# A change to a kernel

A Trainium2 kernel in raw Bass. Each change is traced through the code before it is run; then its result is given, and at the end why.

## The inputs

From the reference program:

~~~python
D_MODEL = 1024
BATCH = 1
SEQ = 128
DEPTH = 2
DEC_BATCH = 1
DEC_SEQ = 512
PAST_LEN = 128
GRID_W = 64
N_EVEN = (DEPTH + 1) // 2
N_ODD = DEPTH // 2
N_MOD = 6
RMS_EPS = 1e-6
ROPE_THETA = 10000.0
NEG_INF = -1e30
Q_BLOCK = 128
CONV_DIM = 512
CONV_W = 3
HEAD_DIM_B = 64
N_HEADS_B = 8
N_KV_B = 2
WINDOW = 128
BAND_BLOCK = 128
EVEN_IN = 3 * CONV_DIM + (N_HEADS_B + 2 * N_KV_B) * HEAD_DIM_B
EVEN_OUT = CONV_DIM + N_HEADS_B * HEAD_DIM_B
N_HEADS_C = 8
Q_LORA = 384
KV_LORA = 256
NOPE_C = 64
ROPE_C = 32
V_DIM_C = 64
MLA_SCALE = (NOPE_C + ROPE_C) ** -0.5
CHUNK = 128
N_GROUPS_D = 4
GROUP_DIM_D = 128
D_D = N_GROUPS_D * GROUP_DIM_D
ODD_IN = Q_LORA + KV_LORA + ROPE_C + 2 * D_D
ODD_OUT = N_HEADS_C * V_DIM_C + D_D
PEER_HEADS = 8
PEER_DK = 256
N_KEYS = 128
N_EXPERTS = N_KEYS * N_KEYS
PEER_TOPK = 16
PEER_BLOCK = 128
kernel_name = "hybrid_diffusion_prefix_step"
~~~

The reference program's inputs, by name, type and shape:

~~~text
x_prompt: float32 [1, 128, 1024]
x_sample: float32 [1, 512, 1024]
cache_attn_k: float32 [1, 1, 128, 2, 64]
cache_attn_v: float32 [1, 1, 128, 2, 64]
cache_mla_ckv: float32 [1, 1, 128, 256]
cache_mla_krope: float32 [1, 1, 128, 32]
c: float32 [1, 1024]
c_ctx: float32 [1024]
w_mod: float32 [2, 1024, 6144]
b_mod: float32 [2, 6144]
g_norm1: float32 [2, 1024]
g_norm2: float32 [2, 1024]
ev_w_in: float32 [1, 1024, 2304]
ev_conv_w: float32 [1, 3, 512]
ev_sink: float32 [1, 8]
ev_w_out: float32 [1, 1024, 1024]
od_w_in: float32 [1, 1024, 1696]
od_g_qnorm: float32 [1, 384]
od_w_uq: float32 [1, 384, 768]
od_g_kvnorm: float32 [1, 256]
od_w_ukv: float32 [1, 256, 1024]
od_g_sgu: float32 [1, 512]
od_w_spatial: float32 [1, 4, 128, 128]
od_b_spatial: float32 [1, 4, 128]
od_w_out: float32 [1, 1024, 1024]
peer_wq: float32 [2, 1024, 2048]
peer_subkeys: float32 [2, 8, 2, 128, 128]
peer_u: float32 [2, 16384, 1024]
peer_v: float32 [2, 16384, 1024]
g_final: float32 [1024]
~~~

## The kernel

This version passes the check below. Parts that the changes do not touch are left out, as marked.

~~~python
import concourse.bass as bass
from concourse import mybir
from contextlib import ExitStack
P = 128
D, KD = 1024, 8
NP_TOK, NL_TOK = 128, 512
T, NT = 640, 5
HALF = 320
NKEY, PICKS = 128, 128
NH = 8
EPS = 1e-6
SCALE_B, SCALE_C = 64.0 ** -0.5, 96.0 ** -0.5
SPLIT, FOUND = 8, 8
GROUP = 4
# ... lines 15 to 17 left out
    def add(layer, kind, n, made=1, size=1024, together=False):
        first = len(products)
# ... lines 20 to 39 left out
CHUNKS, PRODUCTS = plan()
def slots():
    slot, before, loads, had = [], [], [], {}
# ... lines 43 to 51 left out
SLOT, BEFORE, LOADS = slots()
# ... lines 53 to 56 left out
def build(nc, a):
    F, R, U32, BF = mybir.dt.float32, mybir.dt.float32r, mybir.dt.uint32, mybir.dt.bfloat16
    ALU, ACT, AX = mybir.AluOpType, mybir.ActivationFunctionType, mybir.AxisListType
    ctx = ExitStack()
    with ctx:
# ... lines 62 to 65 left out
        def at(name, shape, off, dt=F):
            return nc.alloc_sbuf_tensor_at(name, shape, dt, offset=off)
        def sb(name, shape, dt=F):
            size = 4
            for n in shape[1:]:
                size *= n
            if dt == BF:
                size //= 2
            off = end[0]
            end[0] += (size + 31) // 32 * 32
# ... lines 76 to 81 stand in the diff
        a_lo = sb("a_lo", [P, KD, T], R)
        w_hi = sb("w_hi", [P, SPLIT, 1024], R)
        w_in = sb("w_in", [P, SPLIT, 1024])
        w_lo = at("w_lo", [P, SPLIT, 1024], end[0] - SPLIT * 4096, R)
        ident = sb("ident", [P, P])
        ones = sb("ones", [P, P])
        iota = sb("iota", [P, P])
        iota_b = sb("iota_b", [P, P], BF)
# ... lines 90 to 94 left out
        mod = sb("mod", [P, 2, 48, 2])
# ... lines 96 to 101 left out
        g_small = sb("g_small", [P, 5])
        stat = sb("stat", [P, 4, 8])
# ... lines 104 to 109 stand in the diff
        picks = at("picks", [P, 3, NT, PICKS], tmp_at)
        a_out_at = end[0]
        a_out = sb("a_out", [P, 2, T])
        work = end[0]
# ... lines 114 to 141 left out
        c_all = at("c_all", [P, 2, D], work + 54272)
        w_mod = at("w_mod", [P, 8, D], work)
        w_mod_b = at("w_mod_b", [P, 2, D], work + 36416)
# ... lines 145 to 152 stand in the diff
        cand = at("cand", [P, NH, 16, 16], work + 40960)
        top_v = at("top_v", [P, 16, 16], work + 49152)
        top_i = at("top_i", [P, 16, 16], work + 50176, U32)
        top_f = at("top_f", [P, 16, 16], work + 51200)
        best = at("best", [P, NH, 16], work + 52224)
# ... lines 158 to 168 stand in the diff
        found = at("found", [P, FOUND, D], work + 16384)
        total = at("total", [P, D], a_out_at)
        unread_v = at("unread_v", [P, D], tmp_at)
        where = at("where", [P, 2, PICKS], work + 45056)
        where_i = at("where_i", [P, 2, PICKS], rope_at, U32)
# ... lines 174 to 181 stand in the diff
        aux = [ctx.enter_context(nc.psum_tensor(f"aux{i}", [P, 2, 512], F)) for i in range(2)]
        const_in = sem("const_in")
        const1_in, cache_in, cache1_in = sem("const1_in"), sem("cache_in"), sem("cache1_in")
        raw_in = [sem(f"raw_in{i}") for i in range(SPLIT)]
        hi_done, lo_done, slot_ready = sem("hi_done"), sem("lo_done"), sem("slot_ready")
# ... lines 187 to 196 left out
        mod_u_in, mod_u_used = [sem(f"mod_u_in{i}") for i in range(4)], sem("mod_u_used")
        mod_v_used, mod_v_sum, c_in = sem("mod_v_used"), sem("mod_v_sum"), sem("c_in")
# ... lines 199 to 209 left out
        lat_norm, lat_hi, lat_lo, kr_ready = sem("lat_norm"), sem("lat_hi"), sem("lat_lo"), sem("kr_ready")
# ... lines 211 to 220 stand in the diff
        hi_v, lo_v, where_ready = sem("hi_v"), sem("lo_v"), sem("where_ready")
# ... lines 222 to 228 left out
        N_CONST, N_CONST1 = 10, 5
# ... lines 230 to 245 stand in the diff
        IN = {l: product_at(l, "in") for l in range(2)}
        DZV = product_at(1, "dzv")
# ... lines 248 to 262 stand in the diff
        SQ = [0, 8, 16, 24, 27, 29, 37]
# ... lines 264 to 280 left out
        def wait(eng, s, value):
            if not isinstance(value, int) or value > 0:
                eng.wait_ge(s, value)
# ... lines 284 to 287 left out
        def input_by_both(l, c):
            return SPLIT_BOTH * l + c - LATE + 1
# ... lines 290 to 301 left out
        def landing(slot, size=1024):
            return w_in[:, slot, 0:size]
# ... lines 304 to 319 left out
        def _(sp):
# ... lines 321 to 336 left out
            for l in range(2):
                for n in range(0 if l else 1, len(CHUNKS)):
                    if CHUNKS[n][0] == l and CHUNKS[n][1] not in ("u", "v"):
# ... lines 340 to 353 left out
                        if l == 0 and n in C_BESIDE:
                            for i in range(*C_BESIDE[n]):
# ... lines 356 to 361 left out
                                sp.dma_start(w_mod_c[:, i % 3], a["w_mod"][0, MODS_C[i]]).then_inc(mod_c_in[i % 3], 16)
                def load_inputs(i, u):
                    if isinstance(i, int) and i == 0:
                        sp.wait_ge(*last_use(BEFORE[UC[l] + u]))
                    else:
# ... lines 367 to 396 stand in the diff
                      .then_inc(raw_in[slot], 16)
# ... lines 398 to 429 stand in the diff
                    load_ag(u, u)
# ... lines 431 to 437 stand in the diff
                        sp.dma_start(w_mod_v[u][:], a["w_mod"][1, MODS_U + u]).then_inc(mod_v_in[u], 16)
                for u in range(GROUP, SPLIT):
                    load_ag(u, u)
                with sp.Fori(1, BODIES) as i:
                    for u in range(SPLIT):
                        load_ag(u + SPLIT * i, u)
                        sp.wait_ge(v_done, NKEY * l - SPLIT + u + 1 + SPLIT * i)
# ... lines 445 to 455 left out
        def _(pool):
# ... lines 457 to 475 left out
            def fetch_row(l, k):
                if PICKS * l + k >= FOUND:
                    pool.wait_ge(added, PICKS * l + k - FOUND + 1)
# ... lines 479 to 481 left out
            def fetch_act(l, k):
                pool.indirect_dma_start(pick_act[:, k:k + 1], None, act_p[l],
                                        bass.IndirectOffsetOnAxis(ap=where_i[:, 1, k:k + 1], axis=0))\
# ... lines 485 to 492 stand in the diff
                    pool.wait_ge(p_st[k], 16 * FOURS // 2 * (l + 1))
                for k in range(PICKS):
                    if k % 4 == 0 and k >= 8:
                        pool.wait_ge(part_ready, 2 * OCTETS * l + k // 4 - 1)
                    if k % 4 == 0:
                        for j in range(k, k + 4):
# ... lines 499 to 509 stand in the diff
            def begin(m):
                pe.wait_ge(lo_done, split_by_pool(PRODUCTS[m][4]))
# ... lines 512 to 683 left out
            def experts(l):
# ... lines 685 to 692 left out
                def prompt_steps(g, first_slot, bank):
# ... lines 694 to 696 left out
                    for k in range(KD):
# ... lines 698 to 701 left out
# ... lines 702 to 709 stand in the diff
                            steps = latent_steps(m0, (c + j) % SPLIT, m0 // 2 + far // 2 * i, split,
                                                 split_value(c + j) + far * i)
# ... lines 712 to 720 stand in the diff
                    return input_by_both(l, c)
# ... lines 722 to 763 stand in the diff
# ... lines 764 to 766 left out
                def chunk_ready(i, u):
                    pe.wait_ge(p_lo, NKEY * l + u + 1 + SPLIT * i)
                    pe.wait_ge(lo_v, value_by_both(l, u) + SPLIT * i)
                def values(i, first=False, past=SPLIT):
                    for u in range(past):
# ... lines 772 to 778 stand in the diff
                            if first and u == 0 and dt == 6:
# ... lines 780 to 906 left out
        def _(act):
# ... lines 908 to 966 left out
            def take_conv(c):
# ... lines 968 to 970 left out
                elif c % 3 == 1:
                    if j:
                        has_taken(act, m - 2)
# ... lines 974 to 980 stand in the diff
# ... lines 981 to 983 left out
                    act.activation(pt_sb[:, v % 2, 0:n], aux[1][:, 0, 0:n], ACT.Copy).then_inc(pt_ready, 1)
                if u >= 4:
                    v = u - 4
                    j, s, b = UNITS0[v]
                    rows = slice(64 * s, 64 * s + 64)
# ... lines 989 to 1028 left out
            def experts(l):
                def activation(slot, m0, made_value, stores, taken_value, c):
                    out = l_out[slot]
                    act.wait_ge(made, made_value)
                    wait(act, a_st[slot], 16 * stores)
                    act.activation(out[:], acc[0][:, m0 % 2, :], ACT.Gelu_apprx_tanh).then_inc(taken[m0 % 2], 1)
                    act.wait_ge(taken[m0 % 2], taken_value)
                    act.dma_start(a["act_s"][l, bass.ds(c, 1), :, P:T].rearrange("o p n -> (o p) n"), out[:])\
                       .then_inc(a_st[slot], 16)
                def prompt(g, k):
                    act.wait_ge(made_p, FOURS * l + g + 1)
                    if not (isinstance(g, int) and g < 2 and l == 0):
                        act.wait_ge(p_st[k], 16 * (FOURS // 2) * l + 8 * (g - k))
# ... lines 1042 to 1111 stand in the diff
                    act.activation(w_hi[:, slot, :], landing(slot), ACT.Copy).then_inc(hi_v, 1)
                def high_p(i, u):
# ... lines 1114 to 1118 left out
                        act.wait_ge(v_done, n - SPLIT + 1)
# ... lines 1120 to 1126 stand in the diff
                high_p(0, 0)
                prompt(FOURS - 1, 1)
# ... lines 1129 to 1139 left out
            def x_complete(l):
                return lambda k: act.wait_ge(v_taken, 16 * l + ADDS.index(("prompt", k)) + 1)
            squares(x, complete=x_complete(0))
# ... lines 1143 to 1148 stand in the diff
                take(m, vv[:, 2 * i:2 * i + n, :], acc[m % 2][:, 0:n, :], ACT.Gelu_apprx_tanh)
# ... lines 1150 to 1210 left out
            for u in range(NUNIT + 2):
                if u >= 2:
                    v = u - 2
                    h, b = divmod(v, NT)
                    n = P if b == 0 else T
# ... lines 1216 to 1221 stand in the diff
                    act.activation(y[rows, h // 2, b * P:(b + 1) * P], flat1[rows, 768:896], ACT.Copy)\
# ... lines 1223 to 1236 left out
        def _(dve):
            steps = [0]
            def note(ins):
                ins.then_inc(dve_step, 1)
                steps[0] += 1
            def settle():
                dve.wait_ge(dve_step, steps[0])
            def step(ins):
                note(ins)
                settle()
# ... lines 1247 to 1289 left out
            def add_bias(l, first=0, past=48):
                step(dve.tensor_tensor(mod[:, l, first:past], mod[:, l, first:past],
                                       b_mod[:, l, first:past].unsqueeze(2).to_broadcast([P, past - first, 2]),
                                       ALU.add))
# ... lines 1294 to 1303 left out
            def gains(n):
                row = (1, 4)[n % 2]
# ... lines 1306 to 1308 left out
            gains(0)
# ... lines 1310 to 1315 stand in the diff
            dve.wait_ge(lo_ready, KD)
# ... lines 1317 to 1384 left out
            def out_and_route(l):
# ... lines 1386 to 1400 left out
                if l == 0:
                    add_bias(0, MODS_C.start, MODS_C.stop)
# ... lines 1403 to 1408 stand in the diff
                    note(dve.tensor_copy(scores[:, 0:4, i, :],
# ... lines 1410 to 1508 stand in the diff
                    dve.tensor_tensor(ag[:, k % 4, 0, :], ag[:, k % 4, 0, :], ag[:, k % 4, 1, :], ALU.mult)\
# ... lines 1510 to 1670 left out
           "iota": np.tile(np.arange(NKEY, dtype=f), (P, 1))}
# ... lines 1672 to 1677 left out
        row, col = (t // 64).astype(f), (t % 64).astype(f)
# ... lines 1679 to 1717 left out
    heads = [np.concatenate([w[:, 1536 + 64 * h:1600 + 64 * h] for h in (j, 4 + j)], axis=1) for j in range(4)]
# ... lines 1719 to 1721 left out
    rows = [w[512 + 64 * h:576 + 64 * h] for j in range(4) for h in (j, 4 + j)]
# ... lines 1723 to 1753 left out
    data = layout({n: _np.asarray(v) for n, v in inputs.items()})
# ... lines 1755 to 1759 left out
    for name, shape in _OUTS.items():
        args[name] = nc.dram_tensor(f"out_{name}", shape, f32, kind="ExternalOutput").ap()
    for name in ("act_s", "gate_s"):
        args[name] = nc.dram_tensor(name, (2, NKEY, P, T), f32, kind="Internal").ap()
# ... lines 1764 to 1771 left out
~~~

## The check

Each version is built for the chip and then run in the instruction-level simulator with its race detector on. The run must end, and the outputs must be finite and agree with the reference within bounds. A version can fail by a data race, a semaphore race, a deadlock, NaN or inf, wrong values, a read of memory that it has not written, or a refusal by the build. The simulator fills memory that was never written with NaN and refuses most reads of bytes that still belong to an earlier tile. The race detector takes semaphore waits and drains, with what follows from them, as order. Queue order serves between TensorE's matmuls and transposes, except in the row-tile case below; on another engine it does not order a compute instruction's write after an earlier compute instruction's read, whatever the distance. It also counts as data races, when nothing orders them, two engines on one PSUM bank and 32-partition quadrant, reads included; two matmuls from different row tiles of one tiling mode into one bank and quadrant; and two Pool instructions in which different Q7 cores both read or both write the same 16 partitions, the cores being counted from each operand's start partition. A wait on an engine's compute instruction covers its earlier compute instructions. Most reads of SBUF or PSUM bytes last written under another tensor's name are refused, padding included.

## Change 1, to the kernel above

~~~diff
--- before.py
+++ after.py
@@ -76,6 +76,7 @@
             return at(name, shape, off, dt)
         def sem(name):
             return ctx.enter_context(nc.semaphore(name))
+        SPOTS = NKEY * P * NL_TOK
         x = sb("x", [P, KD, T])
         act_at = end[0]
         a_hi = sb("a_hi", [P, KD, T], R)
@@ -104,6 +105,7 @@
         ss = sb("ss", [P, 8])
         c_cols = sb("c_cols", [P, KD, 2])
         tok = sb("tok", [P, 1])
+        tokens, asides = sb("tokens", [P, NT - 1]), sb("asides", [P, NT - 1])
         tmp_at = end[0]
         tmp = sb("tmp", [P, 2, T])
         rstd = sb("rstd", [P, T])
@@ -145,8 +147,8 @@
         w_mod_d = [at(f"w_mod_d{i}", [P, D], (work + 49152, tmp_at)[i]) for i in range(2)]
         w_mod_c = at("w_mod_c", [P, 3, D], work + 20480)
         w_mod_v = [at(f"w_mod_v{i}", [P, D], act_at + 32768 + 4096 * i) for i in range(2)]
-        w_mod_u = at("w_mod_u", [P, 4, D], work)
-        unread_u = at("unread_u", [P, 2, D], work + 16384)
+        w_mod_u = at("w_mod_u", [P, 4, D], work + 12288)
+        unread_u = at("unread_u", [P, 2, D], work + 28672)
         unread = at("unread", [P, D], a_out_at)
         scores = at("scores", [P, NT, 16, NKEY], work)
         subk = at("subk", [P, 16, NKEY], work + 40960)
@@ -158,11 +160,12 @@
         place = at("place", [P, NH, 16], work + 52736, U32)
         part_i = at("part_i", [P, NH, 16], work + 53248, U32)
         part_f = at("part_f", [P, NH, 16], work + 53760)
-        gates = [at(f"gates{i}", [P, NKEY, 32], work + 16384 * i) for i in range(2)]
-        one_a = at("one_a", [P, 8, NKEY], work + 32768, BF)
-        one_b = at("one_b", [P, 8, 3, NKEY], work + 34816, BF)
-        picks_t = at("picks_t", [P, 5, T], work + 40960)
-        part_b = at("part_b", [P, T], work + 32768, BF)
+        gate_v = at("gate_v", [P, NT - 1, PICKS], work + 8192)
+        spot_i = at("spot_i", [P, NT - 1, PICKS], work + 10240, U32)
+        spot, repeated = at("spot", [P, PICKS], work + 49152), at("repeated", [P, PICKS], work + 49664)
+        aside, some = at("aside", [P, PICKS], work + 50176), at("some", [P, PICKS], work + 50688)
+        same, same_g = at("same", [P, 16 * 112], work + 40960), at("same_g", [P, 16 * 112], work + 16384)
+        zeros = [at(f"zeros{l}", [P, NL_TOK], work + (34368, 54272)[l]) for l in range(2)]
         ag = at("ag", [P, 4, 2, NL_TOK], work)
         p_his = at("p_his", [P, SPLIT, NL_TOK], act_at, R)
         p_los = at("p_los", [P, SPLIT, NL_TOK], act_at + 16384, R)
@@ -174,8 +177,9 @@
         pick_act = at("pick_act", [P, PICKS], rope_at + 1024)
         part_now = at("part_now", [P, 8], rope_at + 1536)
         p_out = [at("p_out0", [P, 512], mask_at), at("p_out1", [P, 512], rope_at + 2048)]
-        l_out = [at(f"l_out{i}", [P, NL_TOK], (a_out_at, a_out_at + 2048, tmp_at, tmp_at + 2048)[i])
-                 for i in range(4)]
+        l_out = [at(f"l_out{i}", [P, NL_TOK], a_out_at + 2048 * i) for i in range(2)]
+        gate_d = [nc.dram_tensor(f"gate_d{l}", (SPOTS + NL_TOK * PICKS, 1), F, kind="Internal").ap() for l in range(2)]
+        gate_rows = [t[0:SPOTS].rearrange("(c p t) o -> c p (t o)", c=NKEY, p=P) for t in gate_d]
         act_p = [nc.dram_tensor(f"act_p{l}", (NKEY * P * NP_TOK, 1), F, kind="Internal").ap() for l in range(2)]
         act_p_rows = [t.rearrange("(t e) o -> t (e o)", t=NP_TOK) for t in act_p]
         acc = [ctx.enter_context(nc.psum_tensor(f"acc{i}", [P, 2, 512], F)) for i in range(2)]
@@ -211,10 +215,9 @@
         sc_done, sc_read = sem("sc_done"), sem("sc_read")
         subk_in = sem("subk_in")
         shifted, exp_done, picks_ready = sem("shifted"), sem("exp_done"), sem("picks_ready")
-        turned, turned_read = sem("turned"), sem("turned_read")
-        hot_ready, hot_used, gate_read = sem("hot_ready"), sem("hot_used"), sem("gate_read")
-        gates_out = [sem(f"gates_out{i}") for i in range(2)]
-        a_st = [sem(f"a_stored{i}") for i in range(4)]
+        zero_ready, zero_out = sem("zero_ready"), [sem(f"zero_out{l}") for l in range(2)]
+        spots_ready, spots_out = sem("spots_ready"), [sem(f"spots_out{t}") for t in range(NT - 1)]
+        a_st = [sem(f"a_stored{i}") for i in range(2)]
         ag_in = [sem(f"ag_in{i}") for i in range(4)]
         p_made, p_hi, p_lo = sem("p_made"), sem("p_hi"), sem("p_lo")
         v_done, v_taken, v_sum = sem("v_done"), sem("v_taken"), sem("v_sum")
@@ -230,16 +233,17 @@
         BY_DVE = 10
         FIRST_MOD = 16
         MODS_U = 16
-        MODS_AT = range(6 * SPLIT, 7 * SPLIT)
+        MODS_AT = 14 * SPLIT
         MODS_LATE = 8
         MODS_B, MODS_D, MODS_C = range(16, 26), range(26, 32), range(32, 40)
         B_BESIDE, D_BESIDE = range(1, 6), (8, 9, 11, 12, 14, 16)
         C_BESIDE = {25: (0, 5), 26: (5, 6), 27: (6, 7), 28: (7, 8)}
         D_AT = (4, 10, 12, 19, 21, 28)
-        EARLY = 7
-        BRIDGE = GROUP
-        LATE = NKEY // 2
+        LATE = 24
         SPLIT_BOTH = NKEY - LATE + NKEY
+        ROUTED = (1, 2, 3, 4, 0)
+        EXP_AT = (12, 24, 40, 56, 72)
+        ZEROS = 16
         OUT = {l: product_at(l, "out") for l in range(2)}
         WQ = {l: product_at(l, "wq") for l in range(2)}
         UM = {l: product_at(l, "u") for l in range(2)}
@@ -248,15 +252,11 @@
         UKV, HEAD = product_at(1, "ukv_v"), product_at(1, "head")
         UC = {l: chunk_at(l, "u") for l in range(2)}
         VC = {l: chunk_at(l, "v") for l in range(2)}
-        PIECES = 2
-        A_EARLY = (EARLY * SPLIT + BRIDGE) // 2
-        A_LATE = (NKEY - EARLY * SPLIT - BRIDGE) // 4
-        A_ALL = (A_EARLY + A_LATE, A_EARLY + A_LATE, A_LATE, A_LATE)
+        A_ALL = (NKEY // 2, NKEY // 2)
         BODIES = NKEY // SPLIT
         NUNIT = NT * NH
         OCTETS = PICKS // 8
         FOURS = NKEY // GROUP
-        GROUPS = NL_TOK // GROUP
         V_BANKS = [(b, h) for b in ("aux1", "aux0", "acc0", "acc1") for h in range(2)]
         ADDS = [("latent", k) for k in range(4)] + [("prompt", k) for k in range(4)] + \
                [(side, k) for k in range(4, KD) for side in ("latent", "prompt")]
@@ -367,30 +367,25 @@
                         sp.wait_ge(made_p, FOURS * l + u // GROUP - 1 + 2 * i)
                     sp.dma_start(landing(u), a["u"][l, bass.ds(u + SPLIT * i, 1)].rearrange("o p n -> (o p) n"))\
                       .then_inc(raw_in[u], 16)
+                def load_modulation(t):
+                    if t >= 4:
+                        sp.wait_ge(mod_u_used, t - 3)
+                    rows = a["w_mod"][0, 40 + t] if t < MODS_LATE else a["w_mod"][1, t - MODS_LATE]
+                    sp.dma_start(w_mod_u[:, t % 4, :], rows).then_inc(mod_u_in[t % 4], 16)
                 for u in range(SPLIT):
                     load_inputs(0, u)
+                with sp.Fori(1, MODS_AT // SPLIT if l == 0 else BODIES) as i:
+                    for u in range(SPLIT):
+                        load_inputs(i, u)
                 if l == 0:
-                    with sp.Fori(1, MODS_AT.start // SPLIT) as i:
-                        for u in range(SPLIT):
-                            load_inputs(i, u)
-                    sp.wait_ge(shifted, 1)
-                    for c in MODS_AT:
+                    sp.wait_ge(shifted, NT)
+                    for t in range(4):
+                        load_modulation(t)
+                    for c in range(MODS_AT, NKEY):
                         load_inputs(c // SPLIT, c % SPLIT)
-                        for t in range(3 * (c - MODS_AT.start), 3 * (c - MODS_AT.start) + 3):
-                            if t >= 4:
-                                sp.wait_ge(mod_u_used, t - 3)
-                            rows = a["w_mod"][0, 40 + t] if t < MODS_LATE else a["w_mod"][1, t - MODS_LATE]
-                            sp.dma_start(w_mod_u[:, t % 4, :], rows).then_inc(mod_u_in[t % 4], 16)
-                if l:
-                    with sp.Fori(1, LATE // SPLIT) as i:
-                        for u in range(SPLIT):
-                            load_inputs(i, u)
-                else:
-                    for i in range(MODS_AT.stop // SPLIT, LATE // SPLIT):
-                        for u in range(SPLIT):
-                            load_inputs(i, u)
-                for u in range(GROUP):
-                    load_inputs(LATE // SPLIT, u)
+                        load_modulation(c - MODS_AT + 4)
+                    for t in range(NKEY - MODS_AT + 4, MODS_LATE + MODS_U):
+                        load_modulation(t)
                 def load_values(c, u):
                     slot = u
                     sp.dma_start(landing(slot), a["v"][l, bass.ds(c, 1)].rearrange("o p n -> (o p) n"))\
@@ -398,32 +393,13 @@
                 def load_ag(c, u):
                     if not (isinstance(c, int) and c < 4):
                         sp.wait_ge(p_lo, NKEY * l + c - 3)
-                    for w, src in enumerate((a["act_s"], a["gate_s"])):
-                        sp.dma_start(ag[:, u % 4, w], src[l, bass.ds(c, 1), :, P:T].rearrange("o p n -> (o p) n"))\
-                          .then_inc(ag_in[u % 4], 16)
-                def store_gates(i, g):
-                    sp.wait_ge(gate_read, GROUPS * l + 8 * g + 8 + 32 * i)
-                    for piece in range(PIECES):
-                        keys = slice(NKEY // PIECES * piece, NKEY // PIECES * (piece + 1))
-                        sp.dma_start(a["gate_s"][l, keys, :, bass.ds(P + 128 * i + 32 * g, 32)]
-                                     .rearrange("e p t -> p e t"), gates[g % 2][:, keys, :])\
-                          .then_inc(gates_out[g % 2], 16)
-                def late(i, g):
-                    for u in range(GROUP):
-                        c = GROUP * (g + 1) + u
-                        load_inputs(LATE // SPLIT + c // SPLIT + 2 * i, c % SPLIT)
-                    store_gates(i, g)
-                with sp.Fori(0, NT - 2) as i:
-                    for g in range(GROUP):
-                        late(i, g)
-                for g in range(GROUP - 1):
-                    late(NT - 2, g)
+                    for w, rows in enumerate((a["act_s"][l, bass.ds(c, 1), :, P:T], gate_rows[l][bass.ds(c, 1)])):
+                        sp.dma_start(ag[:, u % 4, w], rows.rearrange("o p n -> (o p) n")).then_inc(ag_in[u % 4], 16)
                 for u in range(GROUP):
                     sp.wait_ge(*last_use(BEFORE[VC[l] + u]))
                     load_values(u, u)
-                store_gates(NT - 2, GROUP - 1)
-                for k in range(2):
-                    sp.wait_ge(gates_out[k], 16 * PIECES * 2 * (NT - 1) * (l + 1))
+                for t in range(NT - 1):
+                    sp.wait_ge(spots_out[t], 16 * PICKS * (l + 1))
                 for s in range(2):
                     sp.wait_ge(a_st[s], 16 * (A_ALL[s] * l + SPLIT // 2))
                 for u in range(GROUP):
@@ -431,7 +407,7 @@
                 for u in range(GROUP, SPLIT):
                     sp.wait_ge(*last_use(BEFORE[VC[l] + u]))
                     load_values(u, u)
-                for s in range(4):
+                for s in range(2):
                     sp.wait_ge(a_st[s], 16 * A_ALL[s] * (l + 1))
                 if l == 0:
                     for u in range(2):
@@ -485,8 +461,8 @@
                     .then_inc(act_in[k // 4 % 2], 16)
             def values_of(l):
                 pool.wait_ge(where_ready, l + 1)
-                for k in range(2):
-                    pool.wait_ge(gates_out[k], 16 * PIECES * 2 * (NT - 1) * (l + 1))
+                for t in range(NT - 1):
+                    pool.wait_ge(spots_out[t], 16 * PICKS * (l + 1))
                 for k in range(FOUND):
                     fetch_row(l, k)
                 for k in range(2):
@@ -499,11 +475,23 @@
                             fetch_act(l, j)
                     if k >= FOUND:
                         fetch_row(l, k)
+            def scatter_gates(l):
+                pool.wait_ge(zero_out[l], 16 * ZEROS)
+                for n in range(NT - 1):
+                    pool.wait_ge(spots_ready, (NT - 1) * l + n + 1)
+                    for k in range(PICKS):
+                        pool.indirect_dma_start(gate_d[l], bass.IndirectOffsetOnAxis(ap=spot_i[:, n, k:k + 1], axis=0),
+                                                gate_v[:, n, k:k + 1], None).then_inc(spots_out[n], 16)
+            pool.memset(zeros[0][:], 0.0).then_inc(zero_ready, 1)
             for l in range(2):
+                if l:
+                    pool.wait_ge(mod_v_used, 48 - MODS_U)
+                    pool.memset(zeros[1][:], 0.0).then_inc(zero_ready, 1)
                 for n in range(len(CHUNKS)):
                     if CHUNKS[n][0] == l and CHUNKS[n][1] not in ("u", "v"):
                         split_chunk(n)
                 split_loop(l)
+                scatter_gates(l)
                 values_of(l)
         @block.tensor
         def _(pe):
@@ -702,8 +690,7 @@
                         if k == KD - 1:
                             mm.then_inc(made_p, 1)
                         yield
-                def four_chunks(c, i, far, split, split_value, between=None):
-                    done = 0
+                def four_chunks(c, i, far, split, split_value):
                     for j in range(GROUP + 1):
                         if j < GROUP:
                             m0 = UM[l] + c + j
@@ -712,9 +699,7 @@
                         else:
                             steps = prompt_steps(c // GROUP + far // GROUP * i, c % SPLIT, c // GROUP % 2)
                         for _ in steps:
-                            done += 1
-                            if between is not None and done % 5 == 0:
-                                between(done // 5 - 1)
+                            pass
                 def by_pool(c):
                     return split_by_pool(UC[l] + c)
                 def by_both(c):
@@ -722,42 +707,16 @@
                 def early(i):
                     for c in (0, GROUP):
                         four_chunks(c, i, SPLIT, lo_done, by_pool)
+                def late(i):
+                    for c in (LATE, LATE + GROUP):
+                        four_chunks(c, i, SPLIT, lo_v, by_both)
                 for m in (UM[l] - 2, UM[l] - 1):
                     has_taken(pe, m)
                 early(0)
-                with pe.Fori(1, EARLY) as i:
+                with pe.Fori(1, LATE // SPLIT) as i:
                     early(i)
-                four_chunks(EARLY * SPLIT, 0, 0, lo_done, by_pool)
-                pe.wait_ge(picks_ready, l + 1)
-                for n in range(12 * l, 12 * l + 12):
-                    t, w = 1 + (n - 12 * l) // 3, n % 3
-                    if n >= 4:
-                        pe.wait_ge(turned_read, n - 3)
-                    pe.transpose(aux[(n % 4) // 2][:, n % 2, 0:P], picks[:, w, t, :], ident[:])\
-                      .then_inc(turned, 1)
-                pe.wait_ge(turned_read, 12 * (l + 1))
-                def gates_of_four(n, q):
-                    wait(pe, gate_read, n - 3)
-                    pe.wait_ge(hot_ready, n + 1)
-                    for j in range(4):
-                        tok = (4 * q + j) % 8
-                        for part in range(3):
-                            mm = pe.matmul(aux[(q % 4) // 2][:, q % 2, j * P:(j + 1) * P], one_a[:, tok, :],
-                                           one_b[:, tok, part, :], start=(part == 0), stop=(part == 2))
-                    mm.then_inc(hot_used, 1)
-                def late(i, first=False):
-                    for g in range(GROUP):
-                        c = EARLY * SPLIT + BRIDGE + GROUP * g
-                        def next_four(q):
-                            gates_of_four(GROUPS * l + 8 * g + q + 32 * i, 8 * g + q)
-                        if first and g == 0:
-                            four_chunks(c, 0, 0, lo_done, by_pool, next_four)
-                        else:
-                            four_chunks(c, i, 4 * GROUP, lo_v, by_both, next_four)
-                late(0, first=True)
-                with pe.Fori(1, NT - 1) as i:
+                with pe.Fori(0, (NKEY - LATE) // SPLIT) as i:
                     late(i)
-                four_chunks(NKEY - GROUP, 0, 0, lo_v, by_both)
                 def value_step(dt, u, start, stop):
                     w = u
                     wh, wl = w_hi[:, w, dt * P:(dt + 1) * P], w_lo[:, w, dt * P:(dt + 1) * P]
@@ -772,7 +731,7 @@
                         chunk_ready(i, u)
                         for dt in range(KD):
                             if first and u == 0 and dt == 0:
-                                pe.wait_ge(gate_read, GROUPS * (l + 1))
+                                pe.wait_ge(sc_read, 16 * (l + 1))
                             if first and u == 0 and dt == 4:
                                 for m in (UM[l] + NKEY - 2, UM[l] + NKEY - 1):
                                     has_taken(pe, m)
@@ -974,7 +933,16 @@
                     take(m, halves(gate_c[:]), feature(m))
             for c in range(CONV_FIRST):
                 take_conv(c)
+            def store_zeros(l, n):
+                if n == 0:
+                    act.wait_ge(zero_ready, l + 1)
+                keys = slice(NKEY // ZEROS * n, NKEY // ZEROS * (n + 1))
+                act.dma_start(gate_rows[l][keys].rearrange("e p t -> p e t"),
+                              zeros[l][:].unsqueeze(1).to_broadcast([P, NKEY // ZEROS, NL_TOK]))\
+                   .then_inc(zero_out[l], 16)
             for u in range(NUNIT + 4):
+                if u % 2 == 0 and u // 2 < ZEROS:
+                    store_zeros(0, u // 2)
                 if 3 <= u < NUNIT + 3:
                     v = u - 3
                     n = keys_of(UNITS0[v][2])
@@ -1042,70 +1010,36 @@
                     act.activation(p_out[k][:], acc[1][:, k, :], ACT.Gelu_apprx_tanh).then_inc(taken_p, 1)
                     act.wait_ge(taken_p, FOURS * l + g + 1)
                     act.dma_start(act_p_rows[l][:, bass.ds(4 * P * g, 4 * P)], p_out[k][:]).then_inc(p_st[k], 16)
-                def late_stores(c):
-                    return A_ALL[c % 4] * l + (A_EARLY if c % 4 < 2 else 0) + (c - EARLY * SPLIT - BRIDGE) // 4
-                def early(i):
-                    for u in range(SPLIT):
-                        m0 = UM[l] + u
-                        activation(u % 2, m0, m0 + 1 + SPLIT * i, A_ALL[u % 2] * l + u // 2 + 4 * i,
-                                   m0 // 2 + 1 + 4 * i, SPLIT * i + u)
-                        if u % GROUP == GROUP - 1:
-                            prompt(2 * i + u // GROUP, u // GROUP)
-                early(0)
-                with act.Fori(1, EARLY - 1) as i:
-                    early(i)
-                act.wait_ge(shifted, l + 1)
-                gate_in = picks[:, 2, :, :]
-                act.activation(gate_in, gate_in, ACT.Exp).then_inc(exp_done, 1)
-                early(EARLY - 1)
-                for c in range(SPLIT * EARLY, SPLIT * EARLY + BRIDGE):
-                    m0 = UM[l] + c
-                    activation(c % 2, m0, m0 + 1, A_ALL[c % 2] * l + c // 2, m0 // 2 + 1, c)
-                prompt(SPLIT * EARLY // GROUP, 0)
-                for n in range(12 * l, 12 * l + 12):
-                    t, w = 1 + (n - 12 * l) // 3, n % 3
-                    act.wait_ge(turned, n + 1)
-                    act.activation(picks_t[:, w, t * P:(t + 1) * P], aux[(n % 4) // 2][:, n % 2, 0:P],
-                                   ACT.Copy).then_inc(turned_read, 1)
                 def high_u(c, i):
-                    act.wait_ge(raw_in[c % SPLIT], 16 * LOADS[UC[l] + c] + 32 * i)
+                    act.wait_ge(raw_in[c % SPLIT], 16 * LOADS[UC[l] + c % SPLIT] + 16 * (c // SPLIT) + 16 * i)
                     act.activation(w_hi[:, c % SPLIT, :], landing(c % SPLIT), ACT.Copy).then_inc(hi_v, 1)
-                def take_gates(i, g, q):
-                    n = GROUPS * l + 8 * g + q + 32 * i
-                    act.wait_ge(hot_used, n + 1)
-                    if q == 0:
-                        wait(act, gates_out[g % 2], 16 * PIECES * (2 * (NT - 1) * l + g // 2 + 2 * i))
-                    act.activation(gates[g % 2][:, :, 4 * q:4 * q + 4].rearrange("p e t -> p t e"),
-                                   aux[(q % 4) // 2][:, q % 2, :].rearrange("p (t e) -> p t e", t=4),
-                                   ACT.Copy).then_inc(gate_read, 1)
-                def late(i):
-                    for g in range(GROUP):
-                        first = EARLY * SPLIT + BRIDGE + GROUP * g
-                        def take_chunk(j):
-                            c = first + j
-                            m0 = UM[l] + c
-                            activation(c % 4, m0, m0 + 1 + 16 * i, late_stores(c) + 4 * i,
-                                       m0 // 2 + 1 + 8 * i, c + 16 * i)
-                        take_gates(i, g, 0)
-                        take_chunk(0)
-                        take_gates(i, g, 1)
-                        take_gates(i, g, 2)
-                        take_chunk(1)
-                        take_gates(i, g, 3)
-                        high_u(first + GROUP, i)
-                        take_chunk(2)
-                        take_gates(i, g, 4)
-                        high_u(first + GROUP + 1, i)
-                        take_gates(i, g, 5)
-                        high_u(first + GROUP + 2, i)
-                        take_chunk(3)
-                        high_u(first + GROUP + 3, i)
-                        take_gates(i, g, 6)
-                        prompt(first // GROUP + 4 * i, first // GROUP % 2)
-                        take_gates(i, g, 7)
-                late(0)
-                with act.Fori(1, NT - 1) as i:
-                    late(i)
+                def group(g, i, splits):
+                    for j in range(GROUP):
+                        c = GROUP * g + j
+                        m0 = UM[l] + c
+                        activation(c % 2, m0, m0 + 1 + SPLIT * i, A_ALL[c % 2] * l + c // 2 + 4 * i,
+                                   m0 // 2 + 1 + 4 * i, SPLIT * i + c)
+                        if splits:
+                            for k in ((), (0,), (1,), (2, 3))[j]:
+                                high_u(GROUP * (g + 1) + k, i)
+                    prompt(g + 2 * i, g % 2)
+                def exponentials(n):
+                    act.wait_ge(shifted, NT * l + n + 1)
+                    gate_in = picks[:, 2, ROUTED[n], :]
+                    act.activation(gate_in, gate_in, ACT.Exp).then_inc(exp_done, 1)
+                def bodies(first, past):
+                    with act.Fori(0, past - first) as i:
+                        for g in (2 * first, 2 * first + 1):
+                            group(g, i, True)
+                for g in range(3):
+                    group(g, 0, False)
+                exponentials(0)
+                for g in range(3, 6):
+                    group(g, 0, g == 5)
+                for n in range(1, NT):
+                    exponentials(n)
+                    bodies(EXP_AT[n] // SPLIT, EXP_AT[n + 1] // SPLIT if n < NT - 1 else BODIES - 1)
+                group(30, 0, True)
                 def high_v(i, u):
                     slot = u
                     act.wait_ge(raw_in[slot], 16 * LOADS[VC[l] + u] + 16 * i)
@@ -1120,7 +1054,7 @@
                     act.activation(p_his[:, u, :], ag[:, u % 4, 0, :], ACT.Copy).then_inc(p_hi, 1)
                 for c in range(NKEY - GROUP, NKEY):
                     m0 = UM[l] + c
-                    activation(c % 4, m0, m0 + 1, late_stores(c), m0 // 2 + 1, c)
+                    activation(c % 2, m0, m0 + 1, A_ALL[c % 2] * l + c // 2, m0 // 2 + 1, c)
                     if c in (NKEY - 3, NKEY - 2):
                         for u in range(2):
                             high_v(0, 2 * (c - NKEY + 3) + u)
@@ -1143,6 +1077,8 @@
             for dst, name in ((perm, "perm1"), (rope, "rope1"), (ws_t, "ws_t"), (b_s, "b_s"), (g_sgu, "g_sgu")):
                 act.dma_start(dst[:], a[name]).then_inc(const1_in, 16)
             root()
+            for n in range(4):
+                store_zeros(1, n)
             high(2)
             for i in range(3):
                 m, n = DZV + i, min(2, NT - 2 * i)
@@ -1216,6 +1152,8 @@
                     rows = slice(64 * (h % 2), 64 * (h % 2) + 64)
                     if h + 1 < NH and b in (0, 2):
                         take_head(h + 1, b // 2)
+                    if v % 3 == 0 and 4 + v // 3 < ZEROS:
+                        store_zeros(1, 4 + v // 3)
                     act.wait_ge(pt_done, NUNIT + v + 1)
                     act.activation(pt1[:, 0:n], flat1[:, 0:n], ACT.Copy).then_inc(pt_ready, 1)
                     act.wait_ge(pv_done, NUNIT + v + 1)
@@ -1310,6 +1248,9 @@
             step(dve.tensor_copy(iota_b[:], iota[:]))
             step(dve.tensor_tensor_reduce(out=unread[:, 0:P], in0=ident[:], in1=iota[:], scale=float(NKEY * P),
                                           scalar=0.0, op0=ALU.mult, op1=ALU.add, accum_out=tok[:]))
+            for t in range(NT - 1):
+                step(dve.tensor_scalar(tokens[:, t:t + 1], tok[:], 1.0 / (NKEY * P), float(P * t), ALU.mult, ALU.add))
+            step(dve.tensor_scalar(asides[:], tokens[:], float(PICKS), float(SPOTS), ALU.mult, ALU.add))
             variance()
             normed(0)
             step(dve.memset(u_pad[:], 0.0))
@@ -1403,6 +1344,8 @@
                 gains(2 * l + 1)
                 variance()
                 normed(s + 1)
+                if l == 0:
+                    dve.wait_ge(zero_out[0], 16 * ZEROS)
                 for i in range(16):
                     n = 16 * l + i
                     dve.wait_ge(sc_done, n + 1)
@@ -1410,99 +1353,141 @@
                                          aux[n % 2][:, 0, :].rearrange("p (t k) -> p t k", t=4)))
                     dve.tensor_copy(scores[:, 4, i, :], aux[n % 2][:, 1, 0:P]).then_inc(sc_read, 1)
                 dve.wait_ge(sc_read, 16 * (l + 1))
-            def top16(heads, values, indices, data):
+            def top16(heads, values, indices, data, spend):
                 for half in range(2):
                     r = slice(8 * half, 8 * half + 8)
                     for h in range(heads):
                         note(dve.max(values[:, h, r], data(h)))
                     settle()
+                    spend()
                     for h in range(heads):
                         note(dve.max_index(indices[:, h, r], values[:, h, r], data(h)))
                     settle()
+                    spend()
                     if half == 0:
                         for h in range(heads):
                             note(dve.match_replace(data(h), values[:, h, r], data(h), NEG))
                         settle()
+                        spend()
+            def low_u(l, c):
+                dve.wait_ge(hi_v, input_by_both(l, c))
+                dve.tensor_tensor(w_lo[:, c % SPLIT, :], landing(c % SPLIT), w_hi[:, c % SPLIT, :].bitcast(F),
+                                  ALU.subtract).then_inc(lo_v, 1)
             def route(l):
                 four = [P, NH, 16, 16]
-                for t in range(NT):
-                    top16(16, top_v, top_i, lambda h: scores[:, t, h, :])
+                lows, spent = [LATE], [None]
+                def lows_to(past):
+                    while lows[0] < past:
+                        low_u(l, lows[0])
+                        lows[0] += 1
+                def spend(us):
+                    if spent[0] is not None:
+                        spent[0] += us
+                        while spent[0] > 5.3:
+                            spent[0] -= 5.3
+                            lows_to(min(lows[0] + 1, NKEY))
+                def route_tile(t):
+                    def data(h):
+                        return scores[:, t, h, :]
+                    top16(16, top_v, top_i, data, lambda: spend(3.9))
                     step(dve.tensor_copy(top_f[:], top_i[:]))
                     side = [v[:].rearrange("p (h s) k -> p h s k", s=2) for v in (top_v, top_f)]
                     step(dve.tensor_tensor(cand[:], side[0][:, :, 0, :].unsqueeze(3).to_broadcast(four),
                                            side[0][:, :, 1, :].unsqueeze(2).to_broadcast(four), ALU.add))
-                    top16(NH, best, place, lambda h: cand[:, h].rearrange("p i j -> p (i j)"))
+                    spend(2.5)
+                    top16(NH, best, place, lambda h: cand[:, h].rearrange("p i j -> p (i j)"), lambda: spend(3.1))
                     for s, (amount, op) in enumerate(((4, ALU.logical_shift_right), (15, ALU.bitwise_and))):
                         step(dve.tensor_scalar(part_i[:], place[:], amount, None, op))
                         step(dve.tensor_copy(part_f[:], part_i[:]))
                         step(dve.tensor_tensor(cand[:], part_f[:].unsqueeze(3).to_broadcast(four),
                                                iota[:, 0:16].unsqueeze(1).unsqueeze(1).to_broadcast(four),
                                                ALU.is_equal))
+                        spend(3.1)
                         step(dve.tensor_tensor(cand[:], cand[:],
                                                side[1][:, :, s, :].unsqueeze(2).to_broadcast(four), ALU.mult))
                         step(dve.tensor_reduce(picks[:, s, t, :].rearrange("p (h k) -> p h k", h=NH), cand[:],
                                                AX.X, ALU.add))
+                        spend(4.6)
                     gate = picks[:, 2, t, :].rearrange("p (h k) -> p h k", h=NH)
-                    ins = dve.tensor_tensor(gate, best[:], best[:, :, 0:1].to_broadcast([P, NH, 16]),
-                                            ALU.subtract)
-                    if t < NT - 1:
-                        step(ins)
-                ins.then_inc(shifted, 1)
+                    dve.tensor_tensor(gate, best[:], best[:, :, 0:1].to_broadcast([P, NH, 16]),
+                                      ALU.subtract).then_inc(shifted, 1)
+                    dve.wait_ge(shifted, NT * l + ROUTED.index(t) + 1)
+                    spend(0.3)
+                def share(t):
+                    lows_to(EXP_AT[ROUTED.index(t)])
+                    dve.wait_ge(exp_done, NT * l + ROUTED.index(t) + 1)
+                    every = picks[:, 2, t, :].rearrange("p (h k) -> p h k", h=NH)
+                    sums = best[:, :, 0]
+                    step(dve.tensor_reduce(sums, every, AX.X, ALU.add))
+                    step(dve.reciprocal(sums, sums))
+                    step(dve.tensor_tensor(every, every, sums.unsqueeze(2).to_broadcast([P, NH, 16]), ALU.mult))
+                def place_gates(t):
+                    share(t)
+                    expert, gate, total = some[:], picks[:, 2, t, :], gate_v[:, t - 1, :]
+                    note(dve.tensor_copy(total, gate))
+                    note(dve.memset(repeated[:], 0.0))
+                    step(dve.scalar_tensor_tensor(expert, picks[:, 1, t, :], float(P), picks[:, 0, t, :],
+                                                  ALU.mult, ALU.add))
+                    spend(1.5)
+                    for h in range(1, NH):
+                        n = 16 * h
+                        k, pairs, cost = slice(n, n + 16), [P, 16, n], 0.28 * h + 0.2
+                        eq = same[:, 0:16 * n].rearrange("p (k j) -> p k j", k=16)
+                        eq_g = same_g[:, 0:16 * n].rearrange("p (k j) -> p k j", k=16)
+                        step(dve.tensor_tensor(eq, expert[:, k].unsqueeze(2).to_broadcast(pairs),
+                                               expert[:, 0:n].unsqueeze(1).to_broadcast(pairs), ALU.is_equal))
+                        spend(cost)
+                        note(dve.tensor_tensor(eq_g, eq, gate[:, 0:n].unsqueeze(1).to_broadcast(pairs), ALU.mult))
+                        step(dve.tensor_reduce(spot[:, 0:n], eq.rearrange("p k j -> p j k"), AX.X, ALU.max))
+                        spend(2 * cost)
+                        note(dve.tensor_tensor(repeated[:, 0:n], repeated[:, 0:n], spot[:, 0:n], ALU.max))
+                        step(dve.tensor_reduce(aside[:, 0:16], eq_g, AX.X, ALU.add))
+                        step(dve.tensor_tensor(total[:, k], total[:, k], aside[:, 0:16], ALU.add))
+                        spend(cost + 0.4)
+                    note(dve.tensor_scalar(spot[:], expert, float(NL_TOK), tokens[:, t - 1:t], ALU.mult, ALU.add))
+                    step(dve.tensor_scalar(aside[:], iota[:], asides[:, t - 1:t], None, ALU.add))
+                    step(dve.tensor_tensor(aside[:], aside[:], spot[:], ALU.subtract))
+                    step(dve.tensor_tensor(aside[:], aside[:], repeated[:], ALU.mult))
+                    step(dve.tensor_tensor(spot[:], spot[:], aside[:], ALU.add))
+                    dve.tensor_copy(spot_i[:, t - 1, :], spot[:]).then_inc(spots_ready, 1)
+                    dve.wait_ge(spots_ready, (NT - 1) * l + t)
+                    spend(1.5)
+                route_tile(1)
+                route_tile(2)
+                place_gates(1)
+                spent[0] = 0.0
+                route_tile(3)
+                place_gates(2)
+                route_tile(4)
+                place_gates(3)
+                route_tile(0)
+                place_gates(4)
+                share(0)
+                def modulate_u(t):
+                    row = mod[:, 0, 40 + t] if t < MODS_LATE else mod[:, 1, t - MODS_LATE]
+                    dve.wait_ge(mod_u_in[t % 4], 16 * (t // 4 + 1))
+                    wait(dve, mod_u_used, t)
+                    for c in range(2):
+                        ins = dve.tensor_tensor_reduce(out=unread_u[:, c, :], in0=w_mod_u[:, t % 4, :],
+                                                       in1=c_all[:, c, :], scale=1.0, scalar=0.0, op0=ALU.mult,
+                                                       op1=ALU.add, accum_out=row[:, c:c + 1])
+                    ins.then_inc(mod_u_used, 1)
+                for c in range(lows[0], NKEY):
+                    if l == 0 and c >= MODS_AT:
+                        modulate_u(c - MODS_AT)
+                    low_u(l, c)
+                if l == 0:
+                    for t in range(NKEY - MODS_AT, MODS_LATE + MODS_U):
+                        modulate_u(t)
+                    dve.wait_ge(mod_u_used, MODS_LATE + MODS_U)
+                    add_bias(0, 40, 48)
                 step(dve.scalar_tensor_tensor(where[:, 0, :], picks[:, 1, 0, :], float(P), picks[:, 0, 0, :],
                                               ALU.mult, ALU.add))
                 step(dve.tensor_scalar(where[:, 1, :], where[:, 0, :], tok[:, 0:1], None, ALU.add))
                 if l:
                     step(dve.tensor_scalar(where[:, 0, :], where[:, 0, :], float(NKEY * P), None, ALU.add))
                 dve.tensor_copy(where_i[:], where[:]).then_inc(where_ready, 1)
-                if l == 0:
-                    for t in range(MODS_LATE + MODS_U):
-                        row = mod[:, 0, 40 + t] if t < MODS_LATE else mod[:, 1, t - MODS_LATE]
-                        dve.wait_ge(mod_u_in[t % 4], 16 * (t // 4 + 1))
-                        wait(dve, mod_u_used, t)
-                        for c in range(2):
-                            ins = dve.tensor_tensor_reduce(out=unread_u[:, c, :], in0=w_mod_u[:, t % 4, :],
-                                                           in1=c_all[:, c, :], scale=1.0, scalar=0.0, op0=ALU.mult,
-                                                           op1=ALU.add, accum_out=row[:, c:c + 1])
-                        ins.then_inc(mod_u_used, 1)
-                    dve.wait_ge(mod_u_used, MODS_LATE + MODS_U)
-                    add_bias(0, 40, 48)
-                dve.wait_ge(exp_done, l + 1)
-                every = picks[:, 2, :, :].rearrange("p t (h k) -> p (t h) k", h=NH)
-                sums = cand[:].rearrange("p h i j -> p (h i j)")[:, 0:NT * NH]
-                step(dve.tensor_reduce(sums, every, AX.X, ALU.add))
-                step(dve.reciprocal(sums, sums))
-                dve.tensor_tensor(every, every, sums.unsqueeze(2).to_broadcast([P, NT * NH, 16]), ALU.mult)\
-                   .then_inc(picks_ready, 1)
-                dve.wait_ge(turned_read, 12 * (l + 1))
-                for part in range(2):
-                    gate, rest = picks_t[:, 2 + part, P:T], picks_t[:, 3 + part, P:T]
-                    step(dve.tensor_copy(part_b[:, P:T], gate))
-                    step(dve.tensor_tensor(rest, gate, part_b[:, P:T], ALU.subtract))
-                    step(dve.tensor_copy(gate, part_b[:, P:T]))
             def experts(l):
-                def one_hots(i):
-                    for q in range(32):
-                        n = GROUPS * l + q + 32 * i
-                        wait(dve, hot_used, n - 1)
-                        for j in range(4):
-                            tok = 4 * q + j
-                            column = bass.ds(P + P * i + tok, 1)
-                            dve.tensor_scalar(one_a[:, tok % 8, :], iota_b[:], picks_t[:, 0, column], None,
-                                              ALU.is_equal)
-                            ins = dve.scalar_tensor_tensor(
-                                one_b[:, tok % 8], iota_b[:].unsqueeze(1).to_broadcast([P, 3, NKEY]),
-                                picks_t[:, 1, column], picks_t[:, 2:5, column].to_broadcast([P, 3, NKEY]),
-                                ALU.is_equal, ALU.mult)
-                        ins.then_inc(hot_ready, 1)
-                        for j in ((), (0,), (1,), (2, 3))[max(0, q % 8 - 4)]:
-                            low_u(LATE + GROUP * (q // 8) + j, i)
-                def low_u(c, i):
-                    dve.wait_ge(hi_v, input_by_both(l, c) + 4 * GROUP * i)
-                    dve.tensor_tensor(w_lo[:, c % SPLIT, :], landing(c % SPLIT), w_hi[:, c % SPLIT, :].bitcast(F),
-                                      ALU.subtract).then_inc(lo_v, 1)
-                one_hots(0)
-                with dve.Fori(1, NT - 1) as i:
-                    one_hots(i)
                 def form(i, k):
                     n = NKEY * l + k + SPLIT * i
                     dve.wait_ge(ag_in[k % 4], 32 * (32 * l + k // 4 + 1) + 64 * i)
~~~

### Trace

1. The hunks in order:
 - SPOTS = 128·128·512 = 8388608.
 - `tokens` and `asides`, [P,4] each (16 bytes, padded to 32).
 - `w_mod_u` moves to work+12288, `unread_u` to work+28672.
 - The gates/one-hot buffers go. `gate_v`, `spot_i`, `spot`, `repeated`, `aside`, `some`, `same`, `same_g` and `zeros` arrive.
 - `l_out` drops to 2 slots. DRAM `gate_d` and its view `gate_rows` arrive.
 - Semaphores: `turned`, `turned_read`, `hot_*`, `gate_read` and `gates_out` go; `zero_*` and `spots_*` arrive; `a_st` has 2.
 - Constants: MODS_AT=112, LATE=24, ROUTED, EXP_AT, ZEROS. `A_ALL` becomes (64,64).
 - SP: input loop, modulation loads, value and `ag` loads.
 - Pool: `scatter_gates` and memsets of `zeros`.
 - PE: the one-hot matmuls go; `late` is a Fori of 13.
 - ACT: `store_zeros`, the groups, five exponentials.
 - DVE: static interleave of `low_u` in `route`, `place_gates`, `modulate_u`.

2. Byte map from `work`. `scores` tiles are 8192 bytes: tile 0 at 0, 1 at 8192, 2 at 16384, 3 at 24576, 4 at 32768. `gate_v` is 8192..10240 and `spot_i` 10240..12288, both in tile 1. `same_g` is 16384..23552, in tile 2. `same` is 40960..48128, over `cand`. `spot`/`repeated` lie over `top_v`, `aside`/`some` over `top_i`. `place_gates(1)` is called after `route_tile(1)` and `route_tile(2)`, so both tiles are spent. Each scratch buffer is written before its read: `repeated` by memset, `some` by the first step, `spot[:,0:n]` and `aside[:,0:16]` per h, then `spot` and `aside` whole. That closes.

3. Does `zeros[0]` (34368..36416) get overwritten by `scores` tile 4 while its DMAs run? DVE does `dve.wait_ge(zero_out[0], 16 * ZEROS)` first, and ACT issues u=0,2,..,30, which is 16 stores. `zeros[1]` lies on `c_all`; its memset waits for `mod_v_used` 48−16 = 32. Layer 1 stores number 4 plus v=0,3,..,33, which is 16. Any other tenants of these bytes in layer 1 attention would be in left-out lines.

4. WAR on DVE inside `place_gates`: `note(eq_g)` reads `eq`, the next `step` reduces `eq` and settles, and a later `step` settles the reduction of `eq_g` before the next h rewrites either. Closed by `settle()`, which waits on every counted step.

5. Do ACT exponentials and DVE lows lock? One `route_tile` spends 19.5+2.5+15.5+15.4+0.3 = 53.2; one `place_gates` spends 1.5+39.76+1.5 = 42.76. From 24, lows reach about 34 after tile 3, 42 after place 2, 52 after tile 4, 60 after place 3, 70 after tile 0, 78 after place 4. `high_u` of chunk c is in group c//4−1: chunk 34 in group 7 (before chunk 40, where `exponentials(2)` waits for `shifted` 3), chunk 52 in group 12 (before 56), chunk 70 in group 16 (before 72). Each share has lows at least to the EXP_AT point ACT must reach. No cycle.

6. Do the first modulation loads hit `same_g` while `place_gates(4)` still runs? `shifted` 5 is raised by `route_tile(0)`, before `place_gates(4)`, and slots 1 and 2 of `w_mod_u` are 16384..24576. But SP issues inputs up to chunk 111 first; the load at u=7, i=13 needs `made_p` 0+1−1+26 = 26, so chunks to 103 are made and `low_u(103)` is done. That low comes after about 78, hence after `place_gates(4)` in DVE order. Closed by `made_p`.

7. The modulation interleave: `load_modulation(c-112+4)` waits for `mod_u_used` c−112+1. At c=112, t=4 needs used 1; DVE performs `modulate_u(0)` before `low_u(112)`. At c=115, t=7 needs used 4, and `modulate_u(3)` precedes `low_u(115)`. At c=116, `made_p` 28 needs lows to 111 only. It advances. After the loop SP issues t=20..23; t=23 waits for `mod_u_used` 20, meaning t=0..19 done. DVE does t=16..23 after `low_u(127)`.

8. What follows on those bytes? `ag` is [P,4,2,512] at `work`: slot u at 4096·u, so slot 3 is 12288..16384. `w_mod_u` slot 0 is 12288..16384, exactly the same bytes. Slot 0 holds t=0,4,8,12,16,20. `load_ag(3,3)` writes it under layer 0.

9. Is `load_ag(3,3)` ordered after `modulate_u(20)`? SP's waits between `load_modulation(23)` and it: `last_use(BEFORE[VC[l]+u])` for u<4, `spots_out[t]` at 16·128, and `a_st[s]` at 16·4. `load_ag` itself skips its wait, since c=3 is below 4. `spots_out` comes from Pool, which waits for `spots_ready` 4, raised in `place_gates(4)`, near low 78. `a_st` counts ACT stores of the first eight chunks. The body of `last_use` is left out, but the slots held input chunks, and PE consumption needs lows at most to 127; t=20 comes after `low_u(127)`, and nothing PE or ACT does with inputs depends on it. The largest DVE point covered is `mod_u_used` 20.

10. So the reads of `w_mod_u[:, 0, :]` by `modulate_u(20)` and the `ag[:, 3]` write have no order. The DMA that loads t=20 is not awaited by SP either: `mod_u_in[0]` at 96 is waited for only by DVE. The Trainium skill says two DMAs on one queue are unordered without the completion semaphore, so issue from SP gives no order between these two writes. The removed wait on `gates_out`, whose chain went through one-hots issued after all 24 modulations, used to carry it.

11. Remaining places. `ag` slots 0..2 (0..12288) overlap scores tile 0, `gate_v` and `spot_i`; `spots_out` covers the scatters and the earlier DVE work. The `found` rows (16384..49152) start after `where_ready`, which follows `add_bias` and `mod_u_used` 24, so Pool is ordered where SP is not. The scatter sends repeats to asides past SPOTS; largest value 8388608+65535, exact in fp32.

12. Weighing: routing, exponentials and scatter counts close. The unordered pair on work+12288..16384 exists on every schedule as missing order, though in time the long scatter probably separates them; the race detector goes by order. No earlier certain failure appears in the printed lines. The forecast is a data race between the `ag` slot 3 load and modulation 20 in layer 0.

Verdict before the run: it fails with a data race (chance of passing: 12 in 100).

### Result

The version failed with a data race.

~~~text
RaceCondition: Single-core race (core 0)
WRITE(ag_137) without proper synchronization with prior op READ(w_mod_u_114) which is DVE instruction #1641, but this WRITE is only synchronized with DVE instructions through #1638. The current op is SDMA packets on HWDGE queue of SP (qSPDynamicHW) engines 0,1,2,3,4,5,6,7,8,9,10,11,12,13,14,15 (#244 on engine 0).
Prior Instruction I-21753 : DVE TENSOR_TENSOR_REDUCE out=[dt.float32@unread_u_115_set+1024:[[2048, 128], [1, 1024]], dt.float32@mod_62_set+121:[[192, 128], [1, 1]]] in=[dt.float32@w_mod_u_114_set:[[4096, 128], [1, 1024]], dt.float32@c_all_106_set+1024:[[2048, 128], [1, 1024]], 0, 1] isa_opcode=174 verify=True op_name=TENSOR_TENSOR_REDUCE rd1_en=True subdim=0 shape=CustomDveShape.TTSS imm2=0.0 row=1 perf_max=0 stateful=False 
Current Instruction I-487 :  SP DMACopy out=[dt.float32@ag_137_set+3072:[[4096, 128], [1, 512]]] in=[dt.float32@act_s_set+245888:[[640, 128], [1, 512]]] queue=qSPDynamicHW mode=Copy oob_is_err=True cce_op=AluOpType.bypass single_packet=False ant_dge_precooked=True  update:S[ag_in3]+=16
~~~

## Trying a fix

Steps 8 to 10 found this: `ag_137_set+3072` is `ag` slot 3, loaded by `load_ag(3, 3)`; the read is `modulate_u(20)` from `w_mod_u` slot 0, DVE #1641, with SP ordered only through #1638. SP needs `mod_u_used` at 24 before the layer 0 `ag` loads.

~~~diff
--- before.py
+++ after.py
@@ -403,4 +403,6 @@
                 for s in range(2):
                     sp.wait_ge(a_st[s], 16 * (A_ALL[s] * l + SPLIT // 2))
+                if l == 0:
+                    sp.wait_ge(mod_u_used, MODS_LATE + MODS_U)
                 for u in range(GROUP):
                     load_ag(u, u)
~~~

The count 24 is reached once `modulate_u(23)` completes, so every read of `w_mod_u` and, through `mod_u_in`, every modulation load precedes the `ag` writes. No cycle arises: all 24 loads are issued before the wait, and DVE needs only the input splits, none of the `ag` data. The remaining risk is a second race hidden by the first, likeliest around `total` over `l_out` or `zeros[1]`, whose neighbours are partly left out. Chance of passing: 77 in 100.

The patched version passed the check.

The run confirms that the added wait closes the race, in the simulator only, since no chip ran it. It cures the fault with some surplus order: `mod_u_used` at 21 covers slot 3, and slots 0 to 2 end below `w_mod_u`. It gives up the overlap of modulations 20 to 23 with layer 0's first `ag` loads. "DVE needs only the input splits" is false: it also waits for `mod_u_in` and `exp_done`.

## Why change 1 failed

A wait covers only what precedes the increment it counts. That rule comes from the code and the message; the ring wait on t−3 stops at t=19. Before the change SP waited on `gates_out`, whose chain ran through one-hots issued after all 24 modulations. The Trainium skill's overview calls unsynchronised access to one memory a real hazard, so a chip could get a wrong modulation row; not run.

The trace in hindsight. The forecast was right. Steps 8 to 10 decided it, naming the very pair reported.

Recounted: 53.2 and 42.76 in step 5, the lows 34 to 78, `made_p` 26 in step 6, t=20..23 in step 7, and 8388608+65535 in step 11 all agree.

Step 9 rests on left-out `last_use`, and the result settles that it adds no cover. Step 6 leans on `made_p` covering the lows through a wait in `latent_steps`, whose body is left out, and step 3 on left-out lines for other tenants of `zeros[1]`; the patched version's pass supports both in the simulator. Step 12's "the long scatter probably separates them" is a guess that no run shows. Step 10's pair of DMA writes is unnamed by the message; the patched version orders it too, since DVE waits for `mod_u_in` before each modulation that `mod_u_used` counts.

To carry over. When a change removes a block whose semaphore wait stood before a buffer's reuse, list which reads that wait covered, and check the last loads of each slot: a ring wait on t−3 does not cover the final uses, so the next tenant of those bytes needs some other wait that does.
